# A change to a kernel

A Trainium2 kernel in Tile. Each change is traced through the code before it is run; then its result is given, and at the end why.

## The inputs

From the reference program:

~~~python
D_MODEL = 1024
BATCH = 1
SEQ = 1024
DEPTH = 1
FOX_HEAD_DIM = 64
FOX_HEADS = (D_MODEL // 2) // FOX_HEAD_DIM
FOX_WIDTH = FOX_HEADS * FOX_HEAD_DIM
RET_HEAD_DIM = 128
RET_HEADS = (D_MODEL - FOX_WIDTH) // RET_HEAD_DIM
RET_WIDTH = RET_HEADS * RET_HEAD_DIM
MIX_WIDTH = FOX_WIDTH + RET_WIDTH
D_FF = 256 * int(math.ceil(8 * D_MODEL / 3 / 256))
CONV_WIDTH = 3
Q_BLOCK = 128
RET_CHUNK = 128
ROPE_BASE = 10000.0
LN_EPS = 1e-5
GN_EPS = 1e-6
ALPHA = (2 * DEPTH) ** 0.25
BETA = (8 * DEPTH) ** -0.25
IN_SIZES = [FOX_WIDTH, FOX_WIDTH, FOX_WIDTH, FOX_HEADS,
            RET_WIDTH, RET_WIDTH, RET_WIDTH, RET_WIDTH]
IN_COLS = sum(IN_SIZES)
IN_SPLITS = [int(v) for v in np.cumsum(IN_SIZES)[:-1]]
kernel_name = "fox_retnet_hymba_deepnorm_adaln_layer"
_drawn_inputs = setup_inputs
def setup_inputs(seed: int = 0) -> dict:
    key = jax.random.key(seed)
    ks = jax.random.split(key, 16)
    f32 = jnp.float32
    x = jax.random.normal(ks[0], (BATCH, SEQ, D_MODEL), f32)
    c = jax.random.normal(ks[1], (BATCH, D_MODEL), f32)
    w_ada = jax.random.normal(ks[2], (DEPTH, D_MODEL, 6 * D_MODEL), f32) * D_MODEL ** -0.5
    b_ada = 0.01 * jax.random.normal(ks[3], (DEPTH, 6 * D_MODEL), f32)
    col_scale = np.ones((IN_COLS,), np.float32)
    fv0 = 2 * FOX_WIDTH
    col_scale[fv0:fv0 + FOX_WIDTH] = BETA
    rv0 = 3 * FOX_WIDTH + FOX_HEADS + 2 * RET_WIDTH
    col_scale[rv0:rv0 + RET_WIDTH] = BETA
    w_in = (jax.random.normal(ks[4], (DEPTH, D_MODEL, IN_COLS), f32)
            * D_MODEL ** -0.5 * jnp.asarray(col_scale))
    b_f = 2.0 + 0.1 * jax.random.normal(ks[5], (DEPTH, FOX_HEADS), f32)
    w_out = jax.random.normal(ks[6], (DEPTH, MIX_WIDTH, D_MODEL), f32) * MIX_WIDTH ** -0.5 * BETA
    ln1_g = 1.0 + 0.02 * jax.random.normal(ks[7], (DEPTH, D_MODEL), f32)
    ln1_b = 0.02 * jax.random.normal(ks[8], (DEPTH, D_MODEL), f32)
    w_up = jax.random.normal(ks[9], (DEPTH, D_MODEL, 2 * D_FF), f32) * D_MODEL ** -0.5 * BETA
    conv_w = jax.random.normal(ks[10], (DEPTH, CONV_WIDTH, 2 * D_FF), f32) * CONV_WIDTH ** -0.5
    conv_b = 0.02 * jax.random.normal(ks[11], (DEPTH, 2 * D_FF), f32)
    w_down = jax.random.normal(ks[12], (DEPTH, D_FF, D_MODEL), f32) * D_FF ** -0.5 * BETA
    ln2_g = 1.0 + 0.02 * jax.random.normal(ks[13], (DEPTH, D_MODEL), f32)
    ln2_b = 0.02 * jax.random.normal(ks[14], (DEPTH, D_MODEL), f32)
    return {"x": x, "c": c, "w_ada": w_ada, "b_ada": b_ada, "w_in": w_in,
            "b_f": b_f, "w_out": w_out, "ln1_g": ln1_g, "ln1_b": ln1_b,
            "w_up": w_up, "conv_w": conv_w, "conv_b": conv_b, "w_down": w_down,
            "ln2_g": ln2_g, "ln2_b": ln2_b}
def setup_inputs(seed=0):
    import zlib
    import numpy as np
    out = dict(_drawn_inputs(seed))
    spreads = {}
    factors = {'b_ada': 8.0,
     'b_f': 64.0,
     'ln1_g': 7.872,
     'ln1_b': 8.283,
     'conv_b': 8.0,
     'ln2_g': 7.517,
     'ln2_b': 7.871}
    for name, (base, spread) in spreads.items():
        noise = np.random.default_rng([zlib.crc32(name.encode()), seed]).standard_normal(out[name].shape)
        drawn = base * np.exp(spread * noise) if base else spread * noise
        out[name] = __import__('jax').numpy.asarray(drawn.astype(out[name].dtype))
    for name, factor in factors.items():
        out[name] = (out[name] * factor).astype(out[name].dtype)
    return out
~~~

## The kernel

This version passes the check below. Parts that the changes do not touch are left out, as marked.

~~~python
from contextlib import ExitStack
import concourse.bass as bass
import concourse.tile as tile
from concourse import mybir
from concourse.masks import make_identity
from concourse._compat import with_exitstack
F32 = mybir.dt.float32
F32R = mybir.dt.float32r
BF16 = mybir.dt.bfloat16
I32 = mybir.dt.int32
AF = mybir.ActivationFunctionType
ALU = mybir.AluOpType
P = 128
S = 1024
D = 1024
NT = S // P
ND = D // P
FH = 8
RH = 4
DFF = 2816
NFF = DFF // P
ALPHA = 2.0 ** 0.25
LN_EPS = 1e-5
# ... lines 24 to 32 stand in the diff
    tc: tile.TileContext,
    x: bass.AP,
    xT: bass.AP,
    cT: bass.AP,
    ada1: bass.AP,
    ada2: bass.AP,
    b_cols: bass.AP,
    w_ret: bass.AP,
# ... lines 41 to 55 left out
):
    nc = tc.nc
    PS = bass.MemoryType.PSUM
    gp = ctx.enter_context(tc.tile_pool(name="gp", bufs=1))
    cp = ctx.enter_context(tc.tile_pool(name="cp", bufs=1))
    sp = ctx.enter_context(tc.tile_pool(name="sp", bufs=1))
    dp = ctx.enter_context(tc.tile_pool(name="dp", bufs=1, space=bass.MemoryType.DRAM))
    NB = {"H": 16, "VM": 10, "R": 4, "X": 18, "S": 3, "T": 4}
    def slot(tag, shape, dtype, name, padded=None):
        return gp.tile(shape, dtype, tag=tag, bufs=NB[tag], name=name, padded_shape=padded)
# ... lines 66 to 72 stand in the diff
    make_identity(nc, ident)
    identb = cp.tile([P, P], BF16, tag="identb", name="identb")
    nc.vector.tensor_copy(identb, ident)
    epsc = cp.tile([P, 1], F32, tag="epsc", name="epsc")
    nc.vector.memset(epsc, LN_EPS)
    ones = cp.tile([P, P], F32, tag="ones", name="ones")
    nc.vector.memset(ones, 1.0)
    maskb = cp.tile([P, P], BF16, tag="maskb", name="maskb")
# ... lines 81 to 85 left out
    tri = cp.tile([P, P], F32, tag="tri", name="tri")
# ... lines 87 to 93 left out
    bcol = cp.tile([P, 6, ND], F32, tag="bcol", name="bcol")
    nc.sync.dma_start(bcol, b_cols)
    cse = small([P, ND], "cse")
    nc.scalar.activation(cse, cs, AF.Exp, scale=-1.0)
# ... lines 98 to 117 left out
        for _ in range(3):
            root_step(y, t, w, n, nc.vector.tensor_scalar, nc.vector.tensor_tensor)
    ps = ctx.enter_context(tc.tile_pool(name="ps", bufs=1, space=PS))
    def bank2(name):
        return ps.tile([P, 1024], F32, tag="A", bufs=2, name=name)
    def bank(name):
        return ps.tile([P, 512], F32, tag="B", bufs=4, name=name)
    def bcast_rows(src, n):
        return bass.AP(tensor=src.tensor, offset=src.offset, ap=[[0, P], [1, n]])
    order = {}
    def queued(key, fn, *args, **kw):
        if key in order:
            with tc.issue_after(order[key].ins):
                order[key] = fn(*args, **kw)
        else:
            order[key] = fn(*args, **kw)
    gates = dp.tile([2, D], F32, tag="gates", name="gates")
    gcol = cp.tile([P, 2, ND], F32, tag="gcol", name="gcol")
    csb = slot("VM", [P, D], F32, "csb")
    def row_sum(a, sl, out, first, by=None):
# ... lines 138 to 147 stand in the diff
        mm(pt, ahi, wlo, start=False, stop=False)
        mm(pt, alo, whi, start=False, stop=stop)
    def in_turn(*args, **kw):
        queued("PE", nc.tensor.matmul, *args, **kw)
    def vec(fn, **kw):
        return queued("DVE", fn, **kw)
    def vec_scalar(**kw):
        vec(nc.vector.tensor_scalar, **kw)
    def vec_tensor(**kw):
        vec(nc.vector.tensor_tensor, **kw)
    def turn(*args):
        queued("PE", nc.tensor.transpose, *args)
    blk = tc.block(name='r', schedule_with_timeline_sim=True)
    blk.__enter__()
    csp = [bank2(f"csp{q}")[:, :512] for q in range(2)]
    fa = [bank2(f"fa{i}") for i in range(2)]
    first = [fa[0][:, :512], fa[0][:, 512:], fa[1][:, :512], fa[1][:, 512:]]
    first += [bank(f"fb{i}") for i in range(3)]
    w0 = []
    mod1 = cp.tile([P, ND, 2], F32, tag="mod1", name="mod1")
# ... lines 168 to 174 stand in the diff
        queued("SP", nc.sync.dma_start, bfb, bcast_rows(b_f, FH))
        wgr = tmp([P, 512], F32, "wgr")
        queued("SP", nc.sync.dma_start, wgr[:, 0:64].rearrange("p (j h) -> p j h", h=FH), w_g)
        w1_load(3)
        lnc = cp.tile([P, 2, ND], F32, tag="lnc", name="lnc")
        queued("SP", nc.sync.dma_start, lnc, ln1_cols)
        cw = cp.tile([P, 2 * NFF, 4], F32, tag="cw", name="cw")
        return rc, bfb, wgr, lnc, cw
    def h_cuts(j):
        return [slice(0, 512), slice(512, S)] if j == 0 else [slice(0, S)]
    xts = []
    def h_load(j):
        if j >= ND:
            return
        a = [slot("VM", [P, D], F32, f"ada1_{j}_{k}") for k in range(2)]
        for k in range(2):
            queued("SP", nc.sync.dma_start, a[k], ada1[j, k])
        raw = slot("R", [P, 512], F32, f"wrr0_{j}")
# ... lines 193 to 212 left out
    def h_low(j):
        raw, w = hs[j][1], w0[j]
        queued("DVE", nc.vector.tensor_tensor,
               out=w[:, 1, :], in0=raw, in1=f(w[:, 0, :]), op=ALU.subtract)
    def h_mod(j):
        xt = hs[j][2]
        hi = slot("H", [P, S], F32R, f"hhi{j}")
        sc, sh = mod1[:, j, 0:1], mod1[:, j, 1:2]
        for sl in h_cuts(j):
            queued("ACT", nc.scalar.activation, hi[:, sl], xt[:, sl], AF.Identity,
                   scale=sc, bias=sh)
        queued("ACT", nc.scalar.activation, xt, xt, AF.Identity, scale=sc, bias=sh)
        hhi.append(hi)
    def h_lo(j):
        lo = slot("H", [P, S], F32R, f"hlo{j}")
# ... lines 228 to 233 left out
        for _ in range(n):
# ... lines 235 to 269 left out
    def w1_low(k):
        w, raw = w1[k]
        queued("DVE", nc.vector.tensor_tensor, out=w[:, 1, :], in0=raw, in1=f(w[:, 0, :]),
               op=ALU.subtract)
    for j in range(ND):
# ... lines 275 to 292 left out
        if j + 3 == ND:
            rc, bfb, wgr, lnc, cw = ret_consts()
        if j + 1 == ND:
# ... lines 296 to 300 left out
            w1 = [w for w, _ in w1]
        hi, lo = hhi[j], hlo[j]
        for t in range(3):
            for b, c in enumerate(CO):
                in_turn(first[b], (hi, hi, lo)[t][:, c * P:(c + 1) * P],
                        w0[j][:, (0, 1, 0)[t], :],
                        start=(j == 0 and t == 0), stop=(j == ND - 1 and t == 2))
    rv_d = dp.tile([NT, P, 512], F32, tag="rv_d", name="rv_d")
    V2d = dp.tile([FH, P, NT, P], F32, tag="V2d", name="V2d")
    h12d = dp.tile([2, 4, P, 512], F32, tag="h12d", name="h12d")
    mixR = dp.tile([RH, P, S], F32, tag="mixR", name="mixR")
    def row_proj(c, ws, part, pt):
        if part == 0:
            pt = bank(f"rp{c}") if c % 2 else bank2(f"rp{c}")[:, :512]
        for j in (2 * part, 2 * part + 1):
            three(pt, hhi[j][:, c * P:(c + 1) * P], hlo[j][:, c * P:(c + 1) * P],
# ... lines 317 to 332 stand in the diff
        nc.sync.dma_start(rv_d[c], t)
    def half_tiles(key):
        hop[key] = [[slot("X", [P, 2, 512], F32R, f"r{key}_{u}_{c}") for c in range(2)]
                    for u in range(2)]
    hop = {}
    def t_part(key, j, src):
        hi, lo = (hop[key][u][j // 2][:, j % 2, :] for u in range(2))
        nc.scalar.copy(hi, src)
        vec(nc.vector.tensor_tensor, out=lo, in0=src, in1=f(hi), op=ALU.subtract)
    def t_sums(j):
        if j % 2 == 0:
            for key in ("t2", "t3", "t4"):
                if j == 0:
                    hop[key] = [[], []]
                for u in range(2):
# ... lines 348 to 355 stand in the diff
            op0=ALU.mult, op1=ALU.subtract)
        t_part("t2", j, o2)
        t_part("t3", j, o1)
        t_part("t4", j, e2)
    def t_first(j):
        e1 = xts[j][:, 0:512]
        hi, lo = hhi[j][:, 512:S], hlo[j][:, 512:S]
        nc.scalar.copy(hi, e1)
        vec(nc.vector.tensor_tensor, out=lo, in0=e1, in1=f(hi), op=ALU.subtract)
    def h12_save(j):
        for u, t in enumerate((hhi[j], hlo[j])):
            nc.sync.dma_start(h12d[u, j], f(t[:, 512:S]))
# ... lines 368 to 392 stand in the diff
        nc.scalar.copy(w[:, :, 0, :], raw)
        vec(nc.vector.tensor_tensor, out=w[:, :, 1, :], in0=raw,
            in1=f(w[:, :, 0, :]), op=ALU.subtract)
        return w.rearrange("p j u h -> p j (u h)")
    L = cp.tile([P, NT, FH], F32, tag="L", name="L")
    cum_d = dp.tile([64, P], F32, tag="cum_d", name="cum_d")
    def forget_proj(n, wg):
        sl = slice(n * 512, n * 512 + 512)
        pt = bank(f"pf{n}")
        for j in range(ND):
            in_turn(pt[:2 * FH], wg[:, j, :], hhi[j][:, sl], start=(j == 0), stop=False,
                    skip_group_check=True)
            in_turn(pt[:FH], wg[:, j, 0:FH], hlo[j][:, sl], start=False, stop=(j == ND - 1),
                    skip_group_check=True)
        t = tmp([2 * FH, 512], F32, f"fT{n}")
        nc.scalar.copy(t, pt[:2 * FH])
        return t
    def forget_rows(n, t, pt):
        for i in range(4):
            c = 4 * n + i
            turn(pt[:, c * 2 * FH:(c + 1) * 2 * FH], t[:, i * P:(i + 1) * P],
                 ident[:2 * FH, :2 * FH])
    def forget_out(pt):
        src = pt[:, 0:2 * FH * NT].rearrange("p (c u h) -> p c u h", u=2, h=FH)
# ... lines 417 to 466 stand in the diff
            return h_[j][:, 0:512] if g == 1 else h_[j][:, 512:S]
        if g in (2, 3):
            return h_[j + 4][:, 0:512] if g == 2 else h_[j + 4][:, 512:S]
        return hop[{6: "t2", 7: "t3", 4: "t4"}[g]][u][j // 2][:, j % 2, :]
    def r_prod(p, g, half, pt, start, stop):
        whi, wlo = W["r", p, g]
        for j in (2 * half, 2 * half + 1):
            bh, bl = r_moving(g, 0, j), r_moving(g, 1, j)
            a, b = start and j == 0, stop and j == 3
            in_turn(pt, whi[:, j, :], bh, start=a, stop=False, skip_group_check=True)
            in_turn(pt, whi[:, j, :], bl, start=False, stop=False, skip_group_check=True)
            in_turn(pt, wlo[:, j, :], bh, start=False, stop=b, skip_group_check=True)
    sts, todo = [{} for _ in range(RH)], {}
    def at(t, fn, *args):
        todo.setdefault(t, []).append((fn, args))
    def emit(t):
        for fn, args in sorted(todo.pop(t, []), key=lambda e: RANK.index(e[0])):
            fn(*args)
    def spin(x, n):
        sl = slice(n * 512, n * 512 + 512)
# ... lines 487 to 498 stand in the diff
        t = tmp([P, 512], F32, f"th{len(spins)}")
        nc.scalar.activation(t, x[:, n * 512:n * 512 + 512], AF.Tanh, scale=0.5 * sign)
        spins[id(x), n] = t
    def swish_end(x, n):
        sl = slice(n * 512, n * 512 + 512)
        vec(nc.vector.scalar_tensor_tensor, out=x[:, sl], in0=spins[id(x), n], scalar=1.0,
            in1=x[:, sl], op0=ALU.add, op1=ALU.mult)
    def r_begin(h):
        st = sts[h]
        st["v"] = slot("VM", [P, NT, P], F32, f"rv{h}")
# ... lines 509 to 517 stand in the diff
        pa = bank(f"pa{h}_{c}")
        in_turn(pa[:, 0:128], k, q, start=True, stop=True)
        if c < NT - 1:
            turn(pa[:, 128:256], k, ident)
        sT = sp.tile([P, P], F32, tag="sT", bufs=3, name=f"sT{h}_{c}")
        vec(nc.vector.tensor_tensor, out=sT, in0=pa[:, 0:128], in1=st["dec"], op=ALU.mult)
# ... lines 524 to 543 stand in the diff
        po = bank(f"po{h}_{c}")
        in_turn(po[:, 0:128], st.pop(("sT", c)), st["v"][:, c, :], start=True, stop=(c == 0))
        if c > 0:
            in_turn(po[:, 0:128], st["q"][:, c * P:c * P + P], st["R"][c - 1],
# ... lines 548 to 562 stand in the diff
            root_step(*st["root"], NT, vec_scalar, vec_tensor)
            return
# ... lines 565 to 617 stand in the diff
            if k == 0 and part == 1:
                pf = bank("pfT")
# ... lines 620 to 634 stand in the diff
        e = lt("le")
        nc.scalar.activation(e, L, AF.Abs)
        nc.scalar.activation(e, e, AF.Exp, scale=-1.0)
# ... lines 638 to 679 left out
    def fox_w(h):
        raw = slot("R", [P, ND, P], F32, f"wqkr{h}")
# ... lines 682 to 698 left out
    def fox_proj(h, w, T, t, part, mm=nc.tensor.matmul):
# ... lines 700 to 702 left out
        if part == 0:
            T["pt"] = bank(f"qk{h}_{t}")
        pt = T["pt"]
        for j in (2 * part, 2 * part + 1):
# ... lines 707 to 709 left out
        if part == 3:
            nc.scalar.activation(qh[:64, sl], pt[:64], AF.Copy, scale=-0.125)
            nc.scalar.copy(ks[:64, sl], pt[64:])
            nc.vector.scalar_tensor_tensor(
                out=ql[:64, sl], in0=pt[:64], scalar=-0.125, in1=f(qh[:64, sl]),
                op0=ALU.mult, op1=ALU.subtract,
            )
            nc.vector.tensor_tensor(
                out=ks[64:, sl], in0=pt[64:], in1=f(ks[:64, sl]), op=ALU.subtract
# ... lines 719 to 739 stand in the diff
        x = up_[p][u]
        sts[h][kind] = x
        if kind == "g":
            swish(x, n, -1.0 if u else 1.0)
            at(tick + 2, swish_end, x, n)
        else:
            spin(x, n)
            at(tick + 3, spin_end, x, n)
    up_ = {}
    def r_evac(p, g, st, tick):
        X, YZ = st["X"], st["YZ"]
        lo_, hi_ = slice(0, 512), slice(512, S)
        if g in (1, 6, 5):
            t = tmp([P, 512], F32, f"r{g}_{p}")
# ... lines 754 to 762 left out
        elif g == 3:
            vec(nc.vector.tensor_tensor, out=up_[p][0][:, hi_], in0=YZ[:, hi_], in1=st[6], op=ALU.add)
            u_out(p, 0, 1, tick)
        else:
            nc.scalar.copy(up_[p][1][:, lo_], X)
            u_out(p, 1, 0, tick)
    for p in range(NP):
        st = {"X": bank(f"rX{p}"), "YZ": bank2(f"rY{p}")}
        for gi, g in enumerate(GROUPS):
            pt = {2: st["YZ"][:, 0:512], 5: st["YZ"][:, 512:S], 3: st["YZ"][:, 512:S]}.get(g, st["X"])
            for half in range(2):
                tick = 14 * p + 2 * gi + half
                emit(tick)
                r_prod(p, g, half, pt, g in (1, 2, 5), g in (2, 3, 4))
# ... lines 777 to 802 stand in the diff
                for j in range(4):
                    h12_load(j)
            if (p, gi) == (NP - 1, 5):
# ... lines 806 to 808 left out
    for h in range(FH):
        V2.append(slot("VM", [P, NT, P], F32R, f"V2_{h}"))
        nc.gpsimd.dma_start(V2[h], V2d[h])
    tick = 14 * NP
    for t in range(2):
# ... lines 814 to 825 stand in the diff
        span = (i + 1) * P
        tag = "S" if i % 2 == 0 else "R" if h < FH - 1 else "VM"
        Ssb = slot(tag, [P, S], F32, f"S{h}_{i}")
        cuts = [(0, min(max(span, 256), 512))]
        if span > 512:
            cuts.append((512, max(span, 768)))
        mn = small([P, 1], f"mn{h}_{i}")
        qs = slice(i * P, (i + 1) * P)
        pt = bank2(f"ps{h}_{i}")
# ... lines 835 to 859 left out
    def fox_turn(h, i, Ssb):
# ... lines 861 to 868 left out
        for t in range((i + 4) // 4):
# ... lines 870 to 876 left out
            src = pt[:, :n * P].rearrange("p (k q) -> p k q", q=P)
# ... lines 878 to 881 left out
    def fox_pv(h, g):
# ... lines 883 to 893 left out
        dst = mixF[h // 4, g // 2][a:a + 64, (h // 2) % 2, (g % 2) * 256:(g % 2) * 256 + 256]
        nc.scalar.copy(dst, pv[b:b + 64, :256])
        nc.vector.tensor_tensor(out=dst, in0=pv[a:a + 64, :256], in1=dst, op=ALU.add)
    AB = cp.tile([P, 2, ND], F32, tag="AB", name="AB")
# ... lines 898 to 908 left out
    def cols_lo(key, c, src, sl):
        hi, lo = hop[key][0][c][:, :, sl], hop[key][1][c][:, :, sl]
# ... lines 911 to 923 left out
        pt = bank(f"nT{i}_{q}")
# ... lines 925 to 929 left out
    def h2_out(i, q, pt):
        n, q0 = i % 2, (i // 2) * P
        for b in range(4):
            j = 4 * q + b
            nc.scalar.activation(
                hr[j // 2, n][:, j % 2, q0:q0 + P], pt[:, b * P:(b + 1) * P], AF.Identity,
                scale=AB[:, 0, j:j + 1], bias=AB[:, 1, j:j + 1],
# ... lines 937 to 954 left out
    def h2_sum1(c, sl):
        e1, o1, e2, o2 = h2_part(c, sl)
        nc.vector.tensor_tensor(out=e1, in0=e1, in1=o1, op=ALU.subtract)
    def h2_sum3(c, sl):
        e1, o1, e2, o2 = h2_part(c, sl)
        nc.vector.scalar_tensor_tensor(out=o1, in0=o1, scalar=-1.0, in1=o2, op0=ALU.mult, op1=ALU.add)
    def h2_sum2(c, sl):
        e1, o1, e2, o2 = h2_part(c, sl)
        nc.vector.scalar_tensor_tensor(out=o2, in0=e1, scalar=-1.0, in1=o2, op0=ALU.mult, op1=ALU.subtract)
    def h2_sum4(c, sl):
        e1, o1, e2, o2 = h2_part(c, sl)
# ... lines 966 to 993 left out
    def park_high(k):
        hi, raw = park[k]
        nc.scalar.copy(hi.bitcast(F32R), raw)
    def park_low(k):
        if k in park:
            hi, raw = park[k]
# ... lines 1000 to 1013 left out
    def x_load(i):
        acc = slot("VM", [P, D], F32, f"acc{i}")
# ... lines 1016 to 1027 left out
    def op_split(i, m4):
        half, q0 = i // 4, (i % 4) * P
        s_ = slot("R", [P, 2, 4, P], F32R, f"mxs{i}_{m4}")
        for k in range(2):
            if m4 == 0:
                src = mixF[k, half][:, :, q0:q0 + P]
            else:
                src = rows_[i][:, 256 * k:256 * k + 256].rearrange("p (h s) -> p h s", h=2)
# ... lines 1036 to 1059 left out
    def op_sum(i, n):
        acc, t_ = accs[i], sos[i][:, 512:1024]
# ... lines 1062 to 1067 left out
    def op_mean(i):
# ... lines 1069 to 1074 left out
        nc.scalar.activation(r, r, AF.Sqrt, scale=1.0 / D, bias=epsc)
    def op_norm(i):
        acc, r, nmu = accs[i], osum[i, "r"], osum[i, "nmu"]
        nc.vector.reciprocal(r, r)
        pins["bias"] = nc.vector.tensor_tensor(out=nmu, in0=nmu, in1=r, op=ALU.mult)
        pins["norm"] = nc.scalar.activation(acc, acc, AF.Identity, scale=r, bias=nmu)
        nc.sync.dma_start(x1d[i], acc)
# ... lines 1082 to 1084 left out
        op_mean(i)
        op_norm(i)
    NK = NFF // 2
# ... lines 1088 to 1095 stand in the diff
            with tc.issue_after(pins["nb"].ins):
                nc.sync.dma_start(td[q, k], wdq[t, k][:, n * 512:(n + 1) * 512])
    LAG = 3
    LOWS = [NT * h + i for h in range(FH - 1) for i in ((0, 3, 5) if h in (3, 5) else (3, 5))]
# ... lines 1100 to 1102 left out
    def proj(h, i):
# ... lines 1104 to 1106 left out
        elif h + 1 < FH:
            fox_proj(h + 1, w, T[h + 1], *divmod(i - 3, 4))
    for s_ in range(FH * NT + LAG + 1):
        h, i = divmod(s_, NT)
        if h < FH:
# ... lines 1112 to 1127 left out
            if k is not None:
                park_store(k)
            for v, k in LOWS.items():
                if s_ == max(v - 4, 0):
                    park_load(k)
                if s_ == v - 2:
                    with tc.issue_after(pins["exp"].ins):
# ... lines 1135 to 1137 left out
            fox_pv(r // NT, (r % NT) // 2)
        r = s_ - LAG
        if 0 <= r < FH * NT:
# ... lines 1141 to 1146 stand in the diff
            g_row = slot("S", [P, D], F32, "g_row0")
            nc.sync.dma_start(g_row, bcast_rows(gates[0], D))
        if h == FH - 1:
            for m in LOADS.get(i, ()):
# ... lines 1151 to 1155 left out
        if s_ == FH * NT:
            for q in range(2):
                x_load(q)
                sos[q] = slot("X", [P, S], F32, f"so{q}")
        if s_ == FH * NT + 1:
# ... lines 1161 to 1166 left out
    ra, rb, rs, W = {}, {}, {}, {}
# ... lines 1168 to 1172 left out
    def w_hi(raw, tag, name):
        hi = slot(tag, [P, ND, P], F32R, f"{name}h")
        lo = slot(tag, [P, ND, P], F32R, f"{name}l")
# ... lines 1176 to 1182 left out
    def w_a(ff, tag="X"):
# ... lines 1184 to 1192 left out
    def w_s(ff, tag="X"):
# ... lines 1194 to 1196 left out
    def w_d(ff, tag="X"):
# ... lines 1198 to 1202 left out
    def w_4(ff, tag="S"):
# ... lines 1204 to 1213 left out
    def prod(ff, p, pt, start, stop, sl=slice(0, 512)):
# ... lines 1215 to 1220 left out
        nc.tensor.matmul(pt, whi, bh, start=start, stop=False, skip_group_check=True)
        nc.tensor.matmul(pt, whi, bl, start=False, stop=False, skip_group_check=True)
        nc.tensor.matmul(pt, wlo, bh, start=False, stop=stop, skip_group_check=True)
# ... lines 1224 to 1235 left out
        st = ups[ff]
# ... lines 1237 to 1243 left out
        st = ups[ff]
# ... lines 1245 to 1249 left out
        st, sl = ups[ff], slice(256 * n, 256 * n + 256)
# ... lines 1251 to 1253 left out
        st = ups[ff]
# ... lines 1255 to 1265 left out
        st = ups[ff]
# ... lines 1267 to 1274 left out
        nc.scalar.activation(y, u, AF.Identity, scale=k[2], bias=cw[:, m, 3:4])
# ... lines 1276 to 1285 left out
        st = ups.pop(ff)
# ... lines 1287 to 1350 left out
    for ff in range(NFF):
# ... lines 1352 to 1360 left out
            w_a(ff + 2)
        up_43(ff)
        if ff + 2 < NFF:
# ... lines 1364 to 1369 stand in the diff
    LATE = [(4, k) for k in range(NK - 3, NK)]
    late = []
    def d_src(p, k):
        half = [slice(0, 512), slice(512, 1024)]
# ... lines 1374 to 1378 left out
    def d_prep(p, k):
        raw = slot("R", [P, 2, 512], F32, f"dr{p}_{k}")
        for u, src in enumerate(d_src(p, k)):
            nc.sync.dma_start(raw[:, u, :], src)
        tag = "X" if p == 1 and k < 4 else "HX"[k % 2]
        hi = slot(tag, [P, 2, 512], F32R, f"dh{p}_{k}")
        lo = slot(tag, [P, 2, 512], F32R, f"dl{p}_{k}")
# ... lines 1386 to 1411 left out
    def d_mm(p, k, i, pt, start, stop):
        hi, lo = dops[p, k]
# ... lines 1414 to 1418 left out
    def rest_load(i):
        acc = slot("VM" if i < 4 else "H", [P, D], F32, f"r{i}")
        nc.sync.dma_start(acc, x1d[i])
        fin[i] = [acc, small([P, 2], f"fsum{i}")]
    def finish0(i):
        acc = fin[i][0]
# ... lines 1425 to 1434 left out
    def part(i, n, src):
# ... lines 1436 to 1438 left out
    def result(i, n, src, dst, first):
        acc, sums = fin[i]
# ... lines 1441 to 1448 left out
    def finish1(i):
        acc, sums = fin[i]
# ... lines 1451 to 1458 left out
        nc.scalar.activation(ss, ss, AF.Sqrt, scale=1.0 / D, bias=epsc)
# ... lines 1460 to 1578 left out
def _tables():
    import numpy as np
    f32 = np.float32
    pos = np.arange(S, dtype=f32)
    inv = np.power(f32(10000.0), -np.arange(0, P, 2, dtype=f32) / f32(P)).astype(f32)
    ang = pos[:, None] * inv[None, :]
    co, si = np.cos(ang).T, np.sin(ang).T
    t = np.stack([np.concatenate([co, co]), np.concatenate([-si, si])]).astype(f32)
    trig = t.reshape(2, P, 2, 512).transpose(1, 2, 0, 3)
    h = np.arange(RH, dtype=np.float64)
    lg = np.log1p(-np.exp2(-5.0 - h))
    i = np.arange(P, dtype=np.float64)
    sc = P ** -0.5
# ... lines 1592 to 1600 stand in the diff
    import concourse.bacc as _bacc
    from concourse.bass_utils import run_bass_kernel_spmd as _run
    a = {k: np.asarray(v) for k, v in inputs.items()}
    x = a["x"][0]
    w_ada = a["w_ada"][0].reshape(D, 6, ND, P).transpose(1, 2, 3, 0)
    b_ada = a["b_ada"][0].reshape(6, D)
    w_in = a["w_in"][0]
    cols = b_ada.reshape(6, ND, P).transpose(2, 0, 1)
    trig, dec, rc = _tables()
    qk = np.stack([w_in[:, 0:512].reshape(D, FH, 64), w_in[:, 512:1024].reshape(D, FH, 64)], axis=2)
# ... lines 1611 to 1637 left out
    for name, v in arrs.items():
        v = np.ascontiguousarray(v)
        arrays[f"in_{name}_dram"] = v
        args.append(nc.dram_tensor(f"in_{name}_dram", v.shape, mybir.dt.from_np(v.dtype), kind="ExternalInput").ap())
    args.append(nc.dram_tensor("out_0_dram", (S, D), F32, kind="ExternalOutput").ap())
# ... lines 1643 to 1646 left out
~~~

## The check

Each version is built for the chip and then run in the instruction-level simulator with its race detector on. The run must end, and the outputs must be finite and agree with the reference within bounds. A version can fail by a data race, a semaphore race, a deadlock, NaN or inf, wrong values, a read of memory that it has not written, or a refusal by the build. The simulator fills memory that was never written with NaN and refuses most reads of bytes that still belong to an earlier tile. Tile gives a tile its slot at its first write; tiles of one tag take their slots in the order in which the code first writes them, while other ready work may be reordered; a deadlock over slots is found when the kernel is built.

## Change 1, to the kernel above

~~~diff
--- before.py
+++ after.py
@@ -24,9 +24,10 @@
 GN_EPS = 1e-6
 BIG = 1e30
 RPAIRS = [
-    [("q", 0), ("k", 0)], [("q", 1), ("k", 1)], [("g", 0), ("g", 1)],
-    [("q", 2), ("k", 2)], [("q", 3), ("k", 3)], [("g", 2), ("g", 3)],
+    [("q", 0), ("k", 0)], [("q", 1), ("k", 1)], [("q", 2), ("k", 2)],
+    [("q", 3), ("k", 3)], [("g", 0), ("g", 1)], [("g", 2), ("g", 3)],
 ]
+RGAMMA = [1.0 - 2.0 ** (-5 - h) for h in range(RH)]
 @with_exitstack
 def kernel_body(
     ctx: ExitStack,
@@ -66,7 +67,7 @@
     def tmp(shape, dtype, name):
         return sp.tile(shape, dtype, tag="T", bufs=4, name=name, padded_shape=[P, 512])
     def small(shape, name):
-        return sp.tile(shape, F32, tag="s", bufs=20, name=name)
+        return sp.tile(shape, F32, tag="s", bufs=17, name=name)
     def f(ap):
         return ap.bitcast(F32)
     ident = cp.tile([P, P], F32, tag="ident", name="ident")
@@ -138,10 +139,10 @@
         by = csb[:, sl] if by is None else by
         return dict(out=a[:, sl], in0=a[:, sl], in1=by, scale=1.0, scalar=first,
                     op0=ALU.mult, op1=ALU.add, accum_out=out)
-    def mod_part(m, j, a):
+    def mod_part(m, j, a, by):
         out = mod2[:, m, j:j + 1] if m < 2 else gcol[:, m - 2, j:j + 1]
         queued("DVE", nc.vector.tensor_tensor_reduce,
-               **row_sum(a, slice(0, D), out, bcol[:, 2 + m, j:j + 1]))
+               **row_sum(a, slice(0, D), out, bcol[:, 2 + m, j:j + 1], by))
     hhi, hlo = [], []
     def three(pt, ahi, alo, whi, wlo, start, stop, mm=nc.tensor.matmul):
         mm(pt, ahi, whi, start=start, stop=False)
@@ -168,7 +169,7 @@
     hs = {}
     CO = (4, 5, 6, 7, 0, 1, 2)
     def ret_consts():
-        rc = cp.tile([P, 3, RH], F32, tag="rc", name="rc")
+        rc = cp.tile([P, RH, NT + 1], F32, tag="rc", name="rc")
         queued("SP", nc.sync.dma_start, rc, rcols)
         w1_load(2)
         bfb = cp.tile([P, FH], F32, tag="bfb", name="bfb")
@@ -317,16 +318,13 @@
                   ws[j][:, 0, :], ws[j][:, 1, :], j == 0, j == ND - 1, in_turn)
         return pt
     def fv_out(c, pt):
-        vs = slot("S" if c % 2 else "R", [P, FH // 2, 2, P], F32R, f"vs{c}")
-        hv = pt.rearrange("p (g o d) -> p g o d", o=2, d=64)
-        for o in range(2):
-            a, b = (0, 64) if o == 0 else (64, 0)
-            hi = vs[:, :, o, a:a + 64]
-            nc.scalar.copy(hi, hv[:, :, o, :])
-            vec(nc.vector.tensor_tensor, out=vs[:, :, o, b:b + 64],
-                in0=hv[:, :, o, :], in1=f(hi), op=ALU.subtract)
+        vs = slot("S", [P, FH, 2, 64], F32R, f"vs{c}")
+        src = pt.rearrange("p (h d) -> p h d", d=64)
+        nc.scalar.copy(vs[:, :, 0, :], src)
+        vec(nc.vector.tensor_tensor, out=vs[:, :, 1, :], in0=src, in1=f(vs[:, :, 0, :]),
+            op=ALU.subtract)
         nc.sync.dma_start(V2d.rearrange("h p c d -> p h c d")[:, :, c, :],
-                          f(vs.rearrange("p g o d -> p (g o) d")))
+                          f(vs.rearrange("p h u d -> p h (u d)")))
     def rv_out(c, pt):
         t = tmp([P, 512], F32, f"rvt{c}")
         nc.scalar.copy(t, pt)
@@ -348,8 +346,8 @@
                     hop[key][u].append(slot("X", [P, 2, 512], F32R, f"r{key}_{u}_{j}"))
         e1, o1 = xts[j][:, 0:512], xts[j][:, 512:S]
         e2, o2 = xts[j + 4][:, 0:512], xts[j + 4][:, 512:S]
-        nc.gpsimd.tensor_tensor(out=e1, in0=e1, in1=o1, op=ALU.subtract)
-        nc.gpsimd.tensor_tensor(out=o1, in0=o2, in1=o1, op=ALU.subtract)
+        vec(nc.vector.tensor_tensor, out=e1, in0=e1, in1=o1, op=ALU.subtract)
+        vec(nc.vector.tensor_tensor, out=o1, in0=o2, in1=o1, op=ALU.subtract)
         vec(nc.vector.scalar_tensor_tensor, out=o2, in0=e1, scalar=-1.0, in1=o2,
             op0=ALU.mult, op1=ALU.subtract)
         vec(nc.vector.scalar_tensor_tensor, out=e2, in0=o2, scalar=-1.0, in1=e2,
@@ -368,25 +366,28 @@
     def h12_load(j):
         for u, t in enumerate((hhi[j], hlo[j])):
             nc.gpsimd.dma_start(t[:, 512:S], h12d[u, j])
-    mst = {}
-    def mod_load(n, tag="R"):
+    csd = dp.tile([D], F32, tag="csd", name="csd")
+    mst = {"n": 0, "by": csb, "at": {}}
+    def mod_load(n, tag):
         m, j = divmod(n, ND)
-        if m < 4:
-            mst["next"] = slot(tag, [P, D], F32, f"ada2_{m}_{j}")
-            nc.sync.dma_start(mst["next"], ada2[m, j])
+        mst["at"][n] = slot(tag, [P, D], F32, f"ada2_{m}_{j}")
+        nc.sync.dma_start(mst["at"][n], ada2[m, j])
+    def mod_cond(tag):
+        mst["by"] = slot(tag, [P, D], F32, f"csb{mst['n']}")
+        nc.sync.dma_start(mst["by"], bcast_rows(csd, D))
+    def mod_piece(tag=None):
+        n = mst["n"]
+        m, j = divmod(n, ND)
+        mod_part(m, j, mst["at"].pop(n), mst["by"])
+        if tag is not None:
+            mod_load(n + 1, tag)
+        mst["n"] = n + 1
     def mod_rows(m):
         pt = bank(f"gT{m}")
         turn(pt[:ND, :P], gcol[:, m, :], ident)
         row = tmp([ND, P], F32, f"grow{m}")
         nc.scalar.copy(row, pt[:ND, :P])
         nc.sync.dma_start(gates[m:m + 1, :].rearrange("o (j p) -> (o j) p", p=P), row)
-    def mod_piece(tag="R"):
-        n = mst.get("n", 0)
-        m, j = divmod(n, ND)
-        if m < 4:
-            mod_part(m, j, mst["next"])
-            mod_load(n + 1, tag)
-            mst["n"] = n + 1
     def w_gate():
         w = sp.tile([P, ND, 2, FH], F32R, tag="dec", bufs=1, name="wg")
         raw = wgr[:, 0:64].rearrange("p (j h) -> p j h", h=FH)
@@ -417,50 +418,60 @@
         vec(nc.vector.tensor_tensor, out=L, in0=src[:, :, 0, :],
             in1=bfb.unsqueeze(1).to_broadcast([P, NT, FH]), op=ALU.add)
         vec(nc.vector.tensor_tensor, out=L, in0=src[:, :, 1, :], in1=L, op=ALU.add)
-    ra, rb, rs, W = {}, {}, {}, {}
+    rw, W = {}, {}
     NP = len(RPAIRS)
-    def rw_load(p, u):
-        if p < NP:
-            t = slot("R", [P, ND, P], F32, f"rw{'ab'[u]}{p}")
-            nc.sync.dma_start(t, w_ret[2 * p + u])
-            (ra, rb)[u][p] = t
-    def rw_split(raw, name, dve):
-        hi = slot("X", [P, ND, P], F32R, f"{name}h")
-        lo = slot("X", [P, ND, P], F32R, f"{name}l")
+    def add_to(dst, src):
+        return nc.gpsimd.dma_start(dst, src, accum_op=ALU.add, max_dma_last_dim=2048)
+    def rw_load(p, k):
+        if p >= NP:
+            return
+        a, b = w_ret[2 * p], w_ret[2 * p + 1]
+        t = rw[k, p] = slot("R", [P, 4 if k == "z" else ND, P], F32, f"rw{k}{p}")
+        lo_, hi_ = slice(0, 4), slice(4, 8)
+        if k == "a":
+            nc.sync.dma_start(t, a)
+        elif k == "s":
+            nc.sync.dma_start(t[:, lo_, :], b[:, lo_, :])
+            nc.sync.dma_start(t[:, hi_, :], a[:, lo_, :])
+        elif k == "d":
+            nc.sync.dma_start(t[:, lo_, :], a[:, lo_, :])
+            nc.sync.dma_start(t[:, hi_, :], b[:, hi_, :])
+        else:
+            nc.sync.dma_start(t, a[:, hi_, :])
+    def rw_add(p, step):
+        if p >= NP:
+            return
+        a, b, t = w_ret[2 * p], w_ret[2 * p + 1], rw["s", p]
+        lo_, hi_ = slice(0, 4), slice(4, 8)
+        if step == 0:
+            add_to(t[:, lo_, :], b[:, hi_, :])
+        elif step == 1:
+            add_to(t[:, hi_, :], t[:, lo_, :])
+        elif step == 2:
+            add_to(rw["z", p], t[:, hi_, :])
+        else:
+            add_to(rw["d", p][:, lo_, :], b[:, lo_, :])
+    def rw_split(raw, name, n=ND, tag="X"):
+        if n == 4:
+            w = slot(tag, [P, 2, n, P], F32R, name)
+            hi, lo = w[:, 0], w[:, 1]
+        else:
+            hi, lo = (slot(tag, [P, n, P], F32R, f"{name}{u}") for u in "hl")
         nc.scalar.copy(hi, raw)
-        if dve:
-            vec(nc.vector.tensor_tensor, out=lo, in0=raw, in1=f(hi), op=ALU.subtract)
-        else:
-            nc.gpsimd.tensor_tensor(out=lo, in0=raw, in1=f(hi), op=ALU.subtract)
-        return [(hi[:, k:k + 4, :], lo[:, k:k + 4, :]) for k in (0, 4)]
+        vec(nc.vector.tensor_tensor, out=lo, in0=raw, in1=f(hi), op=ALU.subtract)
+        return [(hi[:, k:k + 4, :], lo[:, k:k + 4, :]) for k in range(0, n, 4)]
     def rw_a(p):
         if p < NP:
-            W["r", p, 1], W["r", p, 2] = rw_split(ra[p], f"rwA{p}", True)
+            W["r", p, 1], W["r", p, 2] = rw_split(rw["a", p], f"rwA{p}")
     def rw_s(p):
         if p < NP:
-            a, b = ra[p], rb[p]
-            s = rs[p] = slot("R", [P, ND, P], F32, f"rws{p}")
-            nc.gpsimd.tensor_tensor(out=s[:, 0:4, :], in0=b[:, 0:4, :], in1=b[:, 4:8, :],
-                                    op=ALU.add)
-            nc.gpsimd.tensor_tensor(out=s[:, 4:8, :], in0=s[:, 0:4, :], in1=a[:, 0:4, :],
-                                    op=ALU.add)
-            W["r", p, 5], W["r", p, 6] = rw_split(s, f"rwS{p}", False)
+            W["r", p, 5], W["r", p, 6] = rw_split(rw["s", p], f"rwS{p}")
     def rw_d(p):
         if p < NP:
-            a, b = ra[p], rb[p]
-            nc.gpsimd.tensor_tensor(out=b[:, 0:4, :], in0=a[:, 0:4, :], in1=b[:, 0:4, :],
-                                    op=ALU.add)
-            W["r", p, 7], W["r", p, 4] = rw_split(b, f"rwD{p}", False)
+            W["r", p, 7], W["r", p, 4] = rw_split(rw["d", p], f"rwD{p}")
     def rw_z(p):
         if p < NP:
-            a, s = ra[p], rs[p]
-            nc.gpsimd.tensor_tensor(out=a[:, 4:8, :], in0=a[:, 4:8, :], in1=s[:, 4:8, :],
-                                    op=ALU.add)
-            w = slot("S", [P, 2, 4, P], F32R, f"rwZ{p}")
-            nc.scalar.copy(w[:, 0], a[:, 4:8, :])
-            vec(nc.vector.tensor_tensor, out=w[:, 1], in0=a[:, 4:8, :], in1=f(w[:, 0]),
-                op=ALU.subtract)
-            W["r", p, 3] = (w[:, 0], w[:, 1])
+            W["r", p, 3], = rw_split(rw["z", p], f"rwZ{p}", 4, "S")
     def r_moving(g, u, j):
         h_ = (hhi, hlo)[u]
         if g in (1, 5):
@@ -487,12 +498,12 @@
         sw = tmp([P, 512], F32, f"sw{len(spins)}")
         nc.scalar.copy(sw[:64], x[64:, sl])
         nc.scalar.copy(sw[64:], x[:64, sl])
-        nc.gpsimd.tensor_tensor(out=sw, in0=sw, in1=tab[n][:, 1, :], op=ALU.mult)
         spins[id(x), n] = sw
     spins = {}
     def spin_end(x, n):
         sl = slice(n * 512, n * 512 + 512)
         sw = spins[id(x), n]
+        vec(nc.vector.tensor_tensor, out=sw, in0=sw, in1=tab[n][:, 1, :], op=ALU.mult)
         vec(nc.vector.tensor_tensor, out=x[:, sl], in0=x[:, sl], in1=tab[n][:, 0, :], op=ALU.mult)
         vec(nc.vector.tensor_tensor, out=x[:, sl], in0=x[:, sl], in1=sw, op=ALU.add)
     def swish(x, n, sign):
@@ -509,9 +520,10 @@
         nc.sync.dma_start(st["v"], rv_d[:, :, h * P:(h + 1) * P].rearrange("c p d -> p c d"))
         st["dec"] = sp.tile([P, P], F32, tag="dec", bufs=1, name=f"dec{h}")
         nc.sync.dma_start(st["dec"], decay[h])
-        st["o"] = slot("VM", [P, NT, P], F32, f"ro{h}")
         st["mv"] = sp.tile([P, NT, 2], F32, tag="mv", bufs=2, name=f"mv{h}")
         st["R"] = []
+        if h == 0:
+            sts.append(bank2("rR"))
     def r_scores(h, c):
         st, cs_ = sts[h], slice(c * P, c * P + P)
         q, k = st["q"][:, cs_], st["k"][:, cs_]
@@ -524,20 +536,17 @@
         st["sT", c] = sT
         if c < NT - 1:
             kz = sp.tile([P, P], F32, tag="kz", bufs=2, name=f"kz{h}_{c}")
-            nc.scalar.activation(kz, pa[:, 128:256], AF.Copy, scale=rc[:, 0, h:h + 1])
+            nc.scalar.activation(kz, pa[:, 128:256], AF.Copy, scale=rc[:, h, c:c + 1])
             st["kz", c] = kz
     def r_state(h, c):
         if c == NT - 1:
             return
         st = sts[h]
-        pb = bank(f"pb{h}_{c}")
-        in_turn(pb[:, 0:128], st.pop(("kz", c)), st["v"][:, c, :], start=True, stop=True)
+        acc = sts[RH][:, h * P:(h + 1) * P]
+        in_turn(acc, st.pop(("kz", c)), st["v"][:, c, :], start=(c == 0), stop=(c == NT - 2),
+                skip_group_check=True)
         R = sp.tile([P, P], F32, tag="Rs", bufs=3, name=f"R{h}_{c}")
-        if c == 0:
-            vec(nc.vector.tensor_copy, out=R, in_=pb[:, 0:128])
-        else:
-            vec(nc.vector.scalar_tensor_tensor, out=R, in0=st["R"][-1],
-                scalar=rc[:, 1, h:h + 1], in1=pb[:, 0:128], op0=ALU.mult, op1=ALU.add)
+        nc.scalar.activation(R, acc, AF.Copy, scale=RGAMMA[h] ** (P * c))
         st["R"].append(R)
     def r_rows(h, c):
         st = sts[h]
@@ -548,15 +557,15 @@
                     start=False, stop=True)
         bs = small([P, 6], f"bs{h}_{c}")
         vec(nc.vector.bn_stats, out=bs, in_=po[:, 0:128])
-        nc.scalar.copy(st["o"][:, c, :], po[:, 0:128])
+        nc.scalar.copy(st["v"][:, c, :], po[:, 0:128])
         vec(nc.vector.bn_aggr, out=st["mv"][:, c, :], in_=bs)
     def r_norm(h, part):
         st = sts[h]
         if part == 0:
             t, r = small([P, NT], f"gt{h}"), small([P, NT], f"gr{h}")
-            vec(nc.vector.tensor_scalar, out=t, in0=st["mv"][:, :, 1], scalar1=rc[:, 2, h:h + 1],
+            vec(nc.vector.tensor_scalar, out=t, in0=st["mv"][:, :, 1], scalar1=rc[:, h, NT:NT + 1],
                 scalar2=None, op0=ALU.mult)
-            vec(nc.vector.tensor_scalar, out=t, in0=t, scalar1=rc[:, 2, h:h + 1], scalar2=GN_EPS,
+            vec(nc.vector.tensor_scalar, out=t, in0=t, scalar1=rc[:, h, NT:NT + 1], scalar2=GN_EPS,
                 op0=ALU.mult, op1=ALU.add)
             st["root"] = [r, t, small([P, NT], f"wg{h}")]
             root_seed(r, t, vec_scalar)
@@ -565,53 +574,65 @@
         r, t, w = st["root"]
         for _ in range(2):
             root_step(r, t, w, NT, vec_scalar, vec_tensor)
-        vec(nc.vector.tensor_scalar, out=r, in0=r, scalar1=rc[:, 2, h:h + 1],
+        vec(nc.vector.tensor_scalar, out=r, in0=r, scalar1=rc[:, h, NT:NT + 1],
             scalar2=(-0.5 if h % 2 else 0.5), op0=ALU.mult, op1=ALU.mult)
         mr = small([P, NT], f"mr{h}")
         vec(nc.vector.scalar_tensor_tensor, out=mr, in0=st["mv"][:, :, 0], scalar=-1.0, in1=r,
             op0=ALU.mult, op1=ALU.mult)
         st["r"], st["mr"] = r, mr
         for c in range(NT):
-            o = st["o"][:, c, :]
+            o = st["v"][:, c, :]
             nc.scalar.activation(o, o, AF.Identity, scale=r[:, c:c + 1], bias=mr[:, c:c + 1])
     def r_gate(h, n):
         st, sl = sts[h], slice(n * 512, n * 512 + 512)
         pt = bank(f"py{h}_{n}")
         for i in range(4):
-            turn(pt[:, i * P:(i + 1) * P], st["o"][:, 4 * n + i, :], ident)
+            turn(pt[:, i * P:(i + 1) * P], st["v"][:, 4 * n + i, :], ident)
         g = st["g"][:, sl]
         vec(nc.vector.tensor_tensor, out=g, in0=pt, in1=g, op=ALU.mult)
         nc.sync.dma_start(mixR[h, :, sl], g)
     RANK = (r_begin, r_rows, r_state, r_scores, spin_end, swish_end, r_norm, r_gate)
     for b, c in enumerate(CO):
         fv_out(c, first[b])
+    nc.sync.dma_start(csd, csb[0:1, :])
     for j in range(4):
         h12_save(j)
     wg = w_gate()
-    for u in range(2):
-        rw_load(0, u)
+    for k in "aszd":
+        rw_load(0, k)
     pt = None
     for part in range(4):
         pt = row_proj(3, w0, part, pt)
         if part == 1:
             t_sums(0)
     fv_out(3, pt)
+    rw_add(0, 0)
+    rw_add(0, 3)
+    mod_load(0, "VM")
     for k, c in enumerate((4, 5, 6, 7)):
         for part in range(4):
             pt = row_proj(c, w1, part, pt)
             if part == 1 and k < 3:
                 t_sums(k + 1)
+            if part == 3:
+                mod_piece("VM")
+        if k == 0:
+            rw_add(0, 1)
+        if k == 1:
+            rw_add(0, 2)
+            rw_a(0)
+            rw_load(1, "a")
+        if k == 3:
+            rw_s(0)
+            rw_load(1, "s")
         rv_out(c, pt)
     fT = [forget_proj(n, wg) for n in range(2)]
-    rw_a(0)
     for j in range(4):
         t_first(j)
-    rw_s(0)
     tab = []
     for n in range(2):
         tab.append(slot("S", [P, 2, 512], F32, f"tab{n}"))
         nc.sync.dma_start(tab[n], trig[:, n])
-    mod_load(0, "VM")
     for k, c in enumerate((0, 1, 2, 3)):
         for part in range(4):
             pt = row_proj(c, w1, part, pt)
@@ -620,15 +641,20 @@
                 for n in range(2):
                     forget_rows(n, fT[n], pf)
                 forget_out(pf)
-            if part % 2:
+            if part == 3:
                 mod_piece("VM")
             if k == 1 and part == 2:
+                rw_z(0)
+                rw_load(1, "z")
+                rw_add(1, 0)
+            if k == 2 and part == 2:
                 rw_d(0)
-            if k == 2 and part == 2:
-                rw_z(0)
+                rw_load(1, "d")
+                rw_add(1, 1)
+            if k == 3 and part == 1:
+                rw_add(1, 3)
+                rw_add(1, 2)
         rv_out(c, pt)
-        if k == 0:
-            rw_load(1, 0)
     def lt(name):
         return sp.tile([P, NT, FH], F32, tag="lt", bufs=4, name=name)
     def log_forget():
@@ -719,21 +745,18 @@
             )
             nc.scalar.copy(qh[64:, sl], f(qh[:64, sl]))
             nc.vector.tensor_copy(ql[64:, sl], f(ql[:64, sl]))
-    START = {0: 18, 1: 34, 2: 60, 3: 75}
     for h in range(RH):
-        p = (0, 1, 3, 4)[h]
-        wide = (2, 2, 2, 1)[h]
-        at(START[h] - 2, r_begin, h)
+        t0 = 14 * h + 19
+        at(t0 - 2, r_begin, h)
         for c in range(NT):
-            t = START[h] + wide * c
+            t = t0 + 2 * c
             at(t, r_scores, h, c)
-            at(t + wide, r_state, h, c)
-            at(t + (5 if wide == 2 else 2), r_rows, h, c)
-        t = START[h] + 7 * wide + (6 if wide == 2 else 3)
-        at(t, r_norm, h, 0)
-        at(t + 1, r_norm, h, 1)
+            at(t + 3, r_state, h, c)
+            at(t + 6, r_rows, h, c)
+        at(t0 + 22, r_norm, h, 0)
+        at(t0 + 23, r_norm, h, 1)
         for n in range(2):
-            at(max(t + 3 + n, 14 * (2 if h < 2 else 5) + 17 + h % 2), r_gate, h, n)
+            at(14 * (5 + h // 2) + 3 + 2 * (h % 2) + n, r_gate, h, n)
     GROUPS = (1, 2, 6, 5, 7, 3, 4)
     def u_out(p, u, n, tick):
         kind, h = RPAIRS[p][u]
@@ -777,26 +800,29 @@
             r_evac(p, g, st, tick)
             if gi == 0 and p > 0:
                 rw_d(p)
+                rw_load(p + 1, "d")
+                rw_add(p + 1, 1)
+            if gi == 1 and p > 0:
+                rw_add(p + 1, 3)
             if gi == 2:
+                rw_add(p + 1, 2) if p > 0 else None
                 rw_a(p + 1)
+                rw_load(p + 2, "a")
             if gi == 4:
                 rw_s(p + 1)
+                rw_load(p + 2, "s")
             if gi == 6:
                 rw_z(p + 1)
-            if gi == 1:
-                rw_load(p + 1, 1)
-            if gi == 6:
-                rw_load(p + 2, 0)
+                rw_load(p + 2, "z")
+                rw_add(p + 2, 0)
             if (p, gi) == (0, 2):
                 Lp = log_forget()
             if (p, gi) == (0, 5):
                 cum = cum_forget(Lp)
             if (p, gi) == (1, 0):
                 cum_store(cum)
-            if gi % 2 == 1 or gi == 6:
-                mod_piece("VM")
-            if (p, gi) == (4, 1):
-                mod_rows(0)
+            if p < 2 and gi % 2 or p == 0 and gi in (2, 6):
+                mod_piece("VM" if mst["n"] < 2 * ND - 1 else None)
             if (p, gi) == (NP - 1, 1):
                 w = fox_w(0)
             if (p, gi) == (NP - 1, 3):
@@ -814,12 +840,11 @@
         for part in range(4):
             emit(tick)
             tick += 1
-            if (t, part) == (0, 2):
-                mod_rows(1)
             fox_proj(0, w, T[0], t, part, in_turn)
     while todo:
         emit(min(todo))
     blk.__exit__(None, None, None)
+    order.clear()
     mixF = {}
     def fox_scores(h, i, T, beside=None):
         qh, ql, ks, nb = T["qh"], T["ql"], T["ks"], T["nb"]
@@ -1088,8 +1113,6 @@
     sd = dp.tile([4, NK, P, 512], F32, tag="sd", name="sd")
     td = dp.tile([4, NK, P, 512], F32, tag="td", name="td")
     wdq = w_down.rearrange("(k t p) d -> t k p d", t=2, p=P)
-    def add_to(dst, src):
-        return nc.gpsimd.dma_start(dst, src, accum_op=ALU.add, max_dma_last_dim=2048)
     def down_base(m):
         for q, k in [divmod(v, NK) for v in range(m, 4 * NK, FH)]:
             t, n = ((0, 0), (1, 1), (1, 1), (1, 0))[q]
@@ -1141,6 +1164,13 @@
             fox_turn(r // NT, r % NT, Sb.pop(r))
         if h < FH and not (i >= 3):
             proj(h, i)
+        if (h, i) == (0, 0):
+            mod_cond("X")
+            mod_load(2 * ND, "X")
+        if 1 <= h <= 4 and i in (1, 5):
+            mod_piece("X" if (h, i) != (4, 5) else None)
+        if (h, i) == (5, 1):
+            mod_rows(0)
         if h == FH - 1 and i == 0:
             for q in range(2):
                 op_load(q)
@@ -1364,6 +1394,13 @@
             w_4(ff + 1)
         w_load(ff + 3, 0)
         geglu(ff)
+        if ff == 1:
+            mod_cond("X")
+            mod_load(3 * ND, "X")
+        if 2 <= ff < 2 + ND:
+            mod_piece("X" if ff < 1 + ND else None)
+        if ff == 3 + ND:
+            mod_rows(1)
     g_row = slot("S", [P, D], F32, "g_row1")
     nc.sync.dma_start(g_row, bcast_rows(gates[1], D))
     dops = {}
@@ -1592,9 +1629,9 @@
     m = -np.exp(-(i[:, None] + 1.0) * lg[None, :]) * sc
     dec = np.where(i[None, :, None] <= i[None, None, :], m.T[:, :, None], 0.0)
     zeta = -np.exp((P - 1.0 - i)[:, None] * lg[None, :]) * sc
-    gch = np.broadcast_to(np.exp(P * lg)[None, :], (P, RH))
+    chunk = np.exp(-P * lg[:, None] * np.arange(NT)[None, :])
     xi = np.exp((i + 1.0)[:, None] * lg[None, :])
-    rc = np.stack([zeta, gch, xi], axis=1)
+    rc = np.concatenate([zeta[:, :, None] * chunk[None], xi[:, :, None]], axis=2)
     return trig.astype(f32), dec.astype(f32), rc.astype(f32)
 def kernel(**inputs):
     import numpy as np
~~~

### Trace

1. The hunks in order.
 - RPAIRS reordered; RGAMMA added.
 - Tag "s" drops from 20 to 17 buffers.
 - mod_part takes its vector as an argument; rc becomes [P, 4, 9].
 - fv_out uses only tag S, with a new layout.
 - Two t_sums subtractions move from gpsimd to the DVE chain.
 - Conditioning: DRAM tile csd, mod_cond, mod_piece.
 - Weights: rw_load, rw_add (accumulating DMA) and rw_split replace gpsimd sums; tags R, X, S.
 - spin's multiply moves to DVE.
 - Retention: one PSUM tile rR (tag A), o stored in "v", new ticks.
 - rw_a(0) and rw_s(0) move into the first w1 loop, before t_first; mod_load(0, "VM") moves before that loop.
 - order.clear(); modulation pieces in the fox and ff loops; host table rc.

2. fv_out layout. The old tile put the high half at columns 0:64 for even heads and 64:128 for odd ones. The new one always writes `vs[:, :, 0, :]` high, `[:, :, 1, :]` low. fox_pv adds both halves `pv[a:a+64]` and `pv[b:b+64]` into mixF, so either order gives the same sum. No value fault shows here.

3. State in PSUM. `acc = sts[RH][:, h * P:(h + 1) * P]` puts four heads in one 2 KiB bank (512 fp32). Does head 1's `start=(c == 0)` clear head 0's bits mid-group? State ticks are 14h+22+2c for c=0..6: head 0 is 22..34, head 1 is 36..48, head 3 is 64..76. Groups never overlap, so the clearing described by the Trainium skill's PSUM page harms nothing. A synchronised read in mid-group is allowed by the same page.

4. State values. zeta is scaled by exp(-128·lg·c), and R is scaled by RGAMMA^(128c). The sum over c' of exp(128·lg·(c-c')) is the old recurrence. At h=0, c=6, exp(128·0.03175·6) is about 4e10, well inside fp32. The algebra closes.

5. sT has 3 buffers. At tick t0+14 both scores(h,7) and scores(h+1,0) are issued. rows(h,4) goes first by RANK, leaving sT 5 and 6, then 7, then the new one as a fourth. It waits for rows(h,5) at t0+16. Between them PE issues r_prod halves of groups 6 and 5, whose weights were split earlier, so PE reaches rows(h,5) without the stalled DVE instruction. po(h,5) needs a tag B bank: rX and pa(h+1,0) are held, two of four. A delay, no cycle. kz stays at two and Rs at three.

6. VM in the pair loop. At p=4: q2, k2, q3, k3, g0, g1, v0..v3 make 10 if these all sit in VM. csb must be gone: mod pieces are 4+4+5+3 = 16, the last with tag None at p=1, gi=5. The count just fits. Rows write o over v[c] only after state(c) read it (tick +3 against +6).

7. Later pieces: (h,i) in 1..4 × {1,5} is 8, n=16..23; ff 2..9 is 8, n=24..31. Rows 0 and 1 follow at (5,1) and ff=11. The X occupancy in those phases is left out, so nothing is concluded there.

8. Accumulating DMAs. `rw_add(0, 1)` reads t[:, lo_] after step 0 added b's upper half, and step 2 reads t[:, hi_] after step 1. These are tile accesses, which the framework orders, and the issuing engine is gpsimd, where the Trainium skill's DMA page places accumulation. s_lo = b_lo+b_hi, s_hi = s_lo+a_lo, z = a_hi+s_hi, d_lo = a_lo+b_lo all match the removed code.

9. Now slots around the moved rw_a(0). Tags of 4 KiB tiles: H 16 (hhi, hlo), VM 10, R 4, X 18, S 3. In the first w1 loop these are alive: w1, 8 tiles (row_proj reads `ws[j]` for j 0..7, and the second loop reads them again); hop, 6 X tiles per even t_sums, so 12 after t_sums(2); csb; the ada2 piece; and the xts not yet finished. The slot lines for xts and w1 are left out, so can their place be inferred?

10. S and R cannot take them. R gets four weight loads (a, s, z, d) and S gets vs, then two tabs while w1 is still alive. H is full. 51 tiles of 4 KiB already come to 204 KiB, so no other pool has room for eight more. w1 and xts therefore lie in VM and X, 28 slots together. The printed order agrees with w1 beside csb in VM (8+1, one left for the ada2 piece) and xts in X. At t_sums(2), X then holds xts 0,1,2,3,6,7 plus 12 hop tiles, exactly 18. w1 in X would give 8+12 = 20 in a version that passes.

11. Before the change: rw_a(0) came after t_sums(3), so X held xts 0..3 plus 12 hop = 16, and rwA made 18. t_first then freed four, and rw_s followed. That order fits exactly.

12. After the change, at the end of k=1: t_sums(0), (1), (2) are issued, freeing xts 4, 5, 6. X holds xts 0,1,2,3,7 and 12 hop tiles, 17. `rw_a(0)` asks for two: rwA0h takes the 18th, written by `nc.scalar.copy(hi, raw)`; rwA0l has none. Who frees one? xts[7], last read in t_sums(3) at k=2, part 1; xts 0..3 in t_first, later still.

13. Can t_sums(3) run ahead? rwA0l's first write is `vec(nc.vector.tensor_tensor, out=lo, ...)`, and t_sums(3) is now wholly `vec` for its sums. `queued` puts each under `tc.issue_after(order[key].ins)`, so every later DVE instruction of the chain stands behind the subtraction. It waits for a slot that only its successors free: a cycle.

14. Does it survive a different split of w1 and xts over VM and X? Together: 8 + 5 + 12 + csb + ada2 piece = 27, plus 2 = 29 against 28. At k=3, rw_s(0): 8 + 4 + 12 + 2 + 2, plus 2 = 30, with t_first behind it in the chain. An unseen w1 tile in S would cover one slot, not both excesses.

15. Other risk: `nc.sync.dma_start(csd, csb[0:1, :])` pairs a [1024] destination with a [1, 1024] source. Whether that is taken is not shown.

16. Weighing: values and PSUM groups close; the X slots in steps 12 to 14 do not, and the cycle needs no special schedule. Its one weak link is the inferred tag of xts. The forecast is a slot deadlock found while building, at rw_a(0) or else rw_s(0).

Verdict before the run: it deadlocks (chance of passing: 24 in 100).

### Result

The version deadlocked.

~~~text
DeadlockException: Deadlock detected!
Tile rwa1_690 (needed by I-691, InstDMACopy from kernel.py::432) is waiting for a slot of tag 'R' of pool 'gp' (bufs=4); all of that tag's slots are held by rwa0_540, rwd0_547, rws0_542, rwz0_545.
Tile rwA0l_687 (needed by I-689, InstTensorTensor from kernel.py::132) is waiting for a slot of tag 'X' of pool 'gp' (bufs=18); all of that tag's slots are held by rt2_0_0_563, rt2_0_2_654, rt2_1_0_564, rt2_1_2_655, rt3_0_0_565, rt3_0_2_656, rt3_1_0_566, rt3_1_2_657, rt4_0_0_567, rt4_0_2_658, rt4_1_0_568, rt4_1_2_659, rwA0h_686, xt0_118, xt1_127, xt2_135, xt3_177, xt7_333.
Tile dec1_1450 (needed by I-1451, InstDMACopy from kernel.py::522) is waiting for a slot of tag 'dec' of pool 'sp' (bufs=1); all of that tag's slots are held by dec0_1209.
If the tiles on a line above must be live at the same time, raise bufs= for their tag or give some of them another tag.
  line 1680, in kernel: with tile.TileContext(nc) as tc:
~~~

## Trying a fix

Steps 12 and 13 found it: rwA0l_687 lacks an X slot (18 held, xt7_333 among them), and I-689 precedes t_sums(3) in the chain. rwa1_690 only waits behind rwa0_540. Step 14's rw_s(0) excess needs mending too. dec1_1450 waits downstream.

~~~diff
--- before.py
+++ after.py
@@ -621,13 +621,13 @@
         if k == 1:
             rw_add(0, 2)
+        if k == 2:
             rw_a(0)
             rw_load(1, "a")
-        if k == 3:
-            rw_s(0)
-            rw_load(1, "s")
         rv_out(c, pt)
     fT = [forget_proj(n, wg) for n in range(2)]
     for j in range(4):
         t_first(j)
+    rw_s(0)
+    rw_load(1, "s")
     tab = []
     for n in range(2):
~~~

After t_sums(3), X holds 12 hop tiles and xt0 to xt3, so rwA makes 18. t_first frees four, rwS makes 16 and rw_d(0) later makes 18. The R order a, s, z, d is unchanged. The main risk is a fault hidden so far: the X slots of the later modulation pieces rest on left-out lines, and the 17 buffers of tag s or the sT stall could bite. Chance of passing: 66 in 100.

The patched version passed the check.

The run confirms that the order of the X claims was the fault and that no hidden fault stops this version; the patched version was not run on a chip. Tag `dec` keeps one buffer, so `dec1_1450` was no deadlock of its own. The patch cures the fault. It gives up splitting `rwA0` one round earlier and `rwS0` inside the first w1 loop, with their next loads. `rw_a(0)` would also fit at k == 3. Neither of the two moves was tested alone.

## Why change 1 failed

The deciding rule is that a tile takes its slot at its first write, while `queued` orders each DVE instruction behind the one before it. A write may then not wait for a slot that only its successors in the chain free. The first half comes from the stated check, the second from the code.

Before the change, `rw_a(0)` came after `t_sums(3)`, and `rw_s(0)` came after `t_first`, so every release they needed stood ahead of them.

On a chip. The build stops while the instructions are being ordered, so no program exists and nothing reaches a chip.

The trace in hindsight. Steps 12 and 13 decided it, and they hold. Steps 9 and 10 inferred, without the left-out slot lines, that xts lie in X. The message confirms that and shows no w1 tile in X; the exact tag of w1 stays unprinted. The second excess in step 14, at `rw_s(0)` on k == 3, was never reached, and the patched version has it removed.

The doubt in step 15 about the `csd` DMA closes too: the patched version keeps that line and passes. The pass also bears out step 5 in that the three `sT` buffers close no cycle. The trace did not foresee the R and dec lines of the message. Both go away with the X cure, without a buffer added to either tag.

To carry over. When work that claims slots moves earlier in a chained queue, count the tag's live tiles at the new place, and check that every release needed does not stand later in that same chain.
